# Two transformer blocks: attention, convolution, routed experts, gMLP, feed-forward, final norm

A Trainium2 kernel in raw Bass, and a series of changes to it. Each change is traced through the code, then its result is given.

The kernel builds one list of instructions per engine in `Queues`; every `op` with `inc` set adds 1 to its engine's semaphore, every DMA adds 16 to its own, and `wait` puts the needed `wait_ge` in front of an instruction. Weights arrive as slabs on the SP queue, and each reuse of a slot waits for the previous slab's `released` token. The PE multiplies into eight PSUM banks whose last reader is kept in `free[b]`, while ACT and DVE evacuate the banks and, with Pool, split operands into high and low parts and apply norms and gates. The first block computes the modulation vectors with `mod_slab` and `mod_late`, then attention, convolution and experts. The first block ends with `combine(7, ...)`, where `squares` gathers a plain and a weighted sum of squares so that two successive norms can be formed from `rs1` and `rs2`.

## The inputs

The reference program's inputs, by name, type and shape:

~~~text
x: float32 [1, 512, 1024]
c: float32 [1, 1024]
ctx: float32 [1, 256, 1024]
c_ctx: float32 [1024]
w_mod: float32 [1, 1024, 6144]
b_mod: float32 [1, 6144]
norm1_g: float32 [1, 1024]
w_in: float32 [1, 1024, 6656]
attn_sink: float32 [1, 4, 4]
conv_w: float32 [1, 3, 1024]
w_proj_attn: float32 [1, 1024, 1024]
w_proj_conv: float32 [1, 1024, 1024]
w_out: float32 [1, 1024, 1024]
norm2_g: float32 [1, 1024]
w_router: float32 [1, 1024, 16]
w_exp_gate: float32 [1, 16, 1024, 1024]
w_exp_up: float32 [1, 16, 1024, 1024]
w_exp_down: float32 [1, 16, 1024, 1024]
final_norm_g: float32 [1024]
positions_2: int32 [1, 512]
mix_norm_g_2: float32 [1, 1024]
w_in_2: float32 [1, 1024, 5888]
gmlp_norm_g_2: float32 [1, 768]
w_spatial_2: float32 [1, 4, 128, 128]
b_spatial_2: float32 [1, 4, 128]
w_branch_a_2: float32 [1, 768, 1024]
w_branch_b_2: float32 [1, 256, 1024]
w_out_2: float32 [1, 1024, 1024]
ffn_norm_g_2: float32 [1, 1024]
w_up_2: float32 [1, 1024, 5632]
conv_w_2: float32 [1, 3, 2816]
conv_b_2: float32 [1, 2816]
w_down_2: float32 [1, 2816, 1024]
final_norm_g_2: float32 [1024]
~~~

## The kernel

This version passes the check below. Parts that the changes do not touch are left out, as marked.

~~~python
from contextlib import ExitStack
import numpy as np
import concourse.bass as bass
from concourse import mybir
P = 128
T = 512
D = 1024
L = 256
NE = 16
CAP = 64
FF = 2816
F32 = mybir.dt.float32
F32R = mybir.dt.float32r
BF16 = mybir.dt.bfloat16
I32 = mybir.dt.int32
ALU = mybir.AluOpType
ACT = mybir.ActivationFunctionType
AX = mybir.AxisListType
TWO_PI_INV = 0.15915494309189535
MAGIC = 12582912.0
C_COS, C_SIN, C_IOTA, C_FREQ, C_SIGN, C_ID = 0, 512, 1024, 1088, 1089, 1090
C_END = C_ID + 128
M_PREV, M_NEXT, M_ID = 0, 128, 256
M_END1 = 384
M2_0, M2_1, M2_2 = 0, 516, 644
M_END2 = 772
def two_pi_parts():
    parts, rest = [], 2.0 * np.pi
    for shift in (9, 21, 33):
        p = np.floor(rest * 2.0**shift) / 2.0**shift
        parts.append(float(p))
        rest -= p
    parts.append(float(np.float32(rest)))
    return parts
class Queues:
    def __init__(self, nc, ctx):
        self.nc = nc
        self.eng = {"pe": nc.tensor, "act": nc.scalar, "dve": nc.vector, "pool": nc.gpsimd, "sp": nc.sync}
        self.items = {k: [] for k in self.eng}
        self.sem = {k: ctx.enter_context(nc.semaphore(f"s_{k}")) for k in ("pe", "act", "dve", "pool")}
# ... lines 41 to 44 left out
    def wait(self, e, tokens):
        for t in tokens:
# ... lines 47 to 51 left out
            name, sem, value = t
            if self.seen[e].get(name, 0) >= value:
                continue
            self.seen[e][name] = value
            self.items[e].append(lambda sem=sem, value=value, e=e: self.eng[e].wait_ge(sem, value))
    def op(self, e, fn, *tokens, inc=True):
        self.wait(e, tokens)
        if inc:
            self.count[e] += 1
            sem = self.sem[e]
            self.items[e].append(lambda: fn(self.eng[e]).then_inc(sem, 1))
            return (e, sem, self.count[e])
        self.items[e].append(lambda: fn(self.eng[e]))
        return None
    def new_sem(self, name):
        return [name, self.ctx.enter_context(self.nc.semaphore(name)), 0]
    def dma(self, e, out, in_, s, *tokens):
        self.wait(e, tokens)
        s[2] += 16
        value, sem = s[2], s[1]
        self.items[e].append(lambda: self.eng[e].dma_start(out, in_).then_inc(sem, 16))
        return (s[0], sem, value)
    def load(self, out, in_, token):
        self.items["sp"].append(lambda: self.eng["sp"].dma_start(out, in_).then_inc(token[1], 16))
    def emit(self, e):
        for f in self.items[e]:
            f()
def build(nc, a, out):
    with ExitStack() as top:
        q = Queues(nc, top)
        sc = ExitStack()
        def sb(name, cols, dt=F32, stack=top, parts=P):
            return stack.enter_context(nc.sbuf_tensor(name, [parts, cols], dt))
        ps = top.enter_context(nc.psum_tensor("ps", [P, 8 * 512], F32))
        def bank(b, lo=0, hi=512):
            return ps[:, b * 512 + lo:b * 512 + hi]
        free = {b: None for b in range(8)}
        def mm(o, l, r, start, stop, *tokens, inc=False):
            return q.op("pe", lambda e: e.matmul(o, l, r, start=start, stop=stop, skip_group_check=True),
                        *tokens, inc=inc)
        def tr(o, i, ident, *tokens, inc=False):
            return q.op("pe", lambda e: e.transpose(o, i, ident), *tokens, inc=inc)
        def act(o, i, f, *tokens, bias=None, scale=None, accum=None):
            kw = {}
            if bias is not None:
                kw["bias"] = bias
            if scale is not None:
                kw["scale"] = scale
            if accum is not None:
                kw["accum_out"] = accum
            return q.op("act", lambda e: e.activation(o, i, f, **kw), *tokens)
        def tt(o, x, y, op, *tokens, e="dve"):
            return q.op(e, lambda g: g.tensor_tensor(o, x, y, op), *tokens)
        def ts(o, x, s1, s2, op0, op1, *tokens, e="dve"):
            return q.op(e, lambda g: g.tensor_scalar(o, x, s1, s2, op0, op1), *tokens)
        def ts1(o, x, s1, op0, *tokens, e="dve"):
            return q.op(e, lambda g: g.tensor_scalar(o, x, s1, None, op0), *tokens)
        def stt(o, x, s, y, op0, op1, *tokens):
            return q.op("dve", lambda g: g.scalar_tensor_tensor(o, x, s, y, op0, op1), *tokens)
        def cp(o, x, *tokens, e="dve"):
            return q.op(e, lambda g: g.tensor_copy(o, x), *tokens)
        NS = 4
# ... lines 114 to 139 left out
        def rows(w, k0, nk, c0, nc_):
            return w[k0 * P:(k0 + nk) * P, c0:c0 + nc_].rearrange("(k p) n -> p k n", p=P)
# ... lines 142 to 144 left out
        def prepare(s):
            for _ in s.steps:
                pass
# ... lines 148 to 164 left out
        def advance():
            soon[:] = [g for g in soon if next(g, soon) is not soon]
        def ahead(s):
            prepare(s)
            k = plan.index(s)
            if k + 1 < len(plan) and slabs.index(plan[k + 1]) <= slabs.index(s) + 3:
                prepare(plan[k + 1])
        lb = {"banks": [0, 1], "n": 0}
        def next_bank():
            b = lb["banks"][lb["n"] % len(lb["banks"])]
            lb["n"] += 1
            return b
        late = []
        def flush():
            run = late[:]
            late.clear()
            for f in run:
                f()
        def lin_t(*args):
            for _ in lin_steps(*args):
                pass
        def lin_wide(s, hh, hl, N, evac, *tokens):
# ... lines 187 to 201 left out
            for m in range(nm):
                free[bs[m]] = evac(m, bank(bs[m], 0, N), done[m - nm])
        def lin_steps(parts, hh, hl, N, evac, *tokens):
            nm = parts[0].cols // P
            tot = sum(s.nk for s in parts)
# ... lines 207 to 233 left out
        def lin_units(s, hh, hl, N, evac, *tokens):
# ... lines 235 to 240 left out
            for m in range(s.cols // P):
# ... lines 242 to 244 left out
                for k in range(s.nk):
                    g = [t[k] if isinstance(t, dict) else t for t in tokens]
                    mm(o, hi[:, k, c], hh[:, k, 0:N], k == 0, False, free[b], tok, *g)
                    mm(o, hi[:, k, c], hl[:, k, 0:N], False, False)
                    t = mm(o, lo[:, k, c], hh[:, k, 0:N], False, k == s.nk - 1, inc=k == s.nk - 1)
                    if k == s.nk - 1:
                        wfree[i] = t
                        free[b] = evac(m, o, t)
                        flush()
                    if k % 2:
                        advance()
                        if near and s not in early and m == 0 and k == 1:
                            soon.append(plan[n].steps)
                        yield
        def lin_n(s, hh, hl, toks, evac, *tokens):
            ahead(s)
            hi, lo, tok, i = s.split
            for n, cols in enumerate(toks):
                b = next_bank()
                o = bank(b, 0, s.cols)
                for k in range(s.nk):
                    w = (free[b], tok) if k == 0 else ()
                    g = [t[k] if isinstance(t, dict) else t for t in tokens]
                    mm(o, hh[:, k, cols], hi[:, k, :], k == 0, False, *w, *g)
                    mm(o, hl[:, k, cols], hi[:, k, :], False, False)
                    t = mm(o, hh[:, k, cols], lo[:, k, :], False, k == s.nk - 1, inc=k == s.nk - 1)
                free[b] = evac(n, o, t)
            wfree[i] = t
        cst = sb("cst", C_END)
        vrow = sb("vrow", 128)
        acc2 = sb("acc2", 512)
        vrow2 = acc2[:, 0:128]
        vt1 = sb("vt1", 112)
        vt2 = sb("vt2", 112)
        sink = sb("sink", 16)
        ones = sb("ones", 128)
        onesrow = sb("onesrow", 512)
        epst = sb("epst", 1)
        halfpi = sb("halfpi", 1)
        cT = sb("cT", 16)
        modT = sb("modT", 96)
        gA1 = sb("gA1", 8)
        gAc = sb("gAc", 8)
        gA2 = sb("gA2", 8)
        mrow = sb("mrow", 256, parts=2)
        small = sb("small", 192)
        tb = sb("tb", 1540)
        state["tb"] = None
        X = sb("X", 4096)
        x_d = nc.dram_tensor("x_spill", (P, 4096), F32, kind="Internal").ap()
        s_sp = q.new_sem("s_sp")
        Xv = X[:, :].rearrange("p (c t) -> p c t", t=T)
        s_cst = q.new_sem("s_cst")
        s_id = q.new_sem("s_id")
        s_snk = q.new_sem("s_snk")
        s_vec = q.new_sem("s_vec")
        s_vec2 = q.new_sem("s_vec2")
        s_x = q.new_sem("s_x")
        s_ctx = q.new_sem("s_ctx")
        s_mask = q.new_sem("s_mask")
        s_out = q.new_sem("s_out")
        ident = cst[:, C_ID:C_ID + 128]
        sc1 = ExitStack()
        KR = sb("KR", 8192, F32R, sc1)
        M = sb("M", 4096, F32, sc1)
        A = sb("A", 4096, F32, sc1)
        V = sb("V", 1536, F32, sc1)
        tb2 = sb("tb2", 1024, F32, sc1)
        tbr = sb("tbr", 512, F32R, sc1)
        mk = sb("mk", M_END1, BF16, sc1)
        wsp[:] = [[sb(f"wsp{i}{h}", 2048, F32R, sc1) for h in "hl"] for i in range(2)]
        H = sb("H", 8192, F32R, sc1)
        Hh = H[:, 0:4096].rearrange("p (c t) -> p c t", t=T)
        Hl = H[:, 4096:8192].rearrange("p (c t) -> p c t", t=T)
        def vec_rows(s, dst, *vs):
            r = 0
            t = None
            for v in vs:
                n = v.shape[0]
                t = q.dma("act", dst[r:r + n, :], v, s)
                r += n
            return t
        def r128(v):
            return v.rearrange("(a p) -> a p", p=P)
        s_c = q.new_sem("s_c")
        crow = acc2[:, 128:256]
        t_cc = vec_rows(s_c, crow, r128(a["c"][0]), r128(a["c_ctx"]))
        t_id = q.dma("act", ident, a["const_a"][:, C_ID:C_ID + 128], s_id)
        t_vec = vec_rows(s_vec, vrow, r128(a["b_mod"][0]), r128(a["norm1_g"][0]),
                         r128(a["norm2_g"][0]), r128(a["final_norm_g"]),
                         a["conv_w"][0].rearrange("k (a p) -> (k a) p", p=P))
        ctok = A[:, 2048:4096].rearrange("p (a d) -> p a d", d=D)
        xtok = M[:, :].rearrange("p (a d) -> p a d", d=D)
        t_ctx = q.dma("act", ctok, a["ctx"][0].rearrange("(a p) d -> p a d", p=P), s_ctx)
        t_x = q.dma("act", xtok, a["x"][0].rearrange("(a p) d -> p a d", p=P), s_x)
        t_vec2 = vec_rows(s_vec2, vrow2, r128(a["mix_norm_g_2"][0]), r128(a["ffn_norm_g_2"][0]),
                          r128(a["final_norm_g_2"]),
                          a["conv_w_2"][0].rearrange("k (a p) -> (k a) p", p=P), r128(a["conv_b_2"][0]))
        t_cst = q.dma("act", cst[:, 0:C_ID], a["const_a"][:, 0:C_ID], s_cst)
        t_sink = q.dma("act", sink[:, :],
                       a["attn_sink"].rearrange("o g j -> o (g j)").to_broadcast([P, 16]), s_snk)
        t_mask = q.dma("pool", mk[:, :], a["const_b"], s_mask)
        t_ones = q.op("pool", lambda e: e.memset(ones[:, :], 1.0 / D))
        t_eps = q.op("pool", lambda e: e.memset(epst[:, :], 1e-6))
        t_onesrow = q.op("pool", lambda e: e.memset(onesrow[:, :], 1.0))
        t_c0 = tr(bank(1, 0, 16), crow[0:16, :], ident[0:16, 0:16], t_id, t_cc, inc=True)
        bmod = vt1[:, 0:48]
        n1g, n2g, fng = vt1[:, 48:56], vt1[:, 56:64], vt1[:, 64:72]
        cw = vt1[:, 72:96]
        cTv = cT[:, :].rearrange("p (k w) -> p k w", w=2)
        t_c = act(cTv[:, :, 0], bank(1, 0, 8), ACT.Silu, t_c0)
        t_c = free[1] = act(cTv[:, :, 1], bank(1, 8, 16), ACT.Silu, t_c0)
        t_vt = {}
        def vectors():
            t = tr(bank(0, 0, 96), vrow[0:96, :], ident[0:96, 0:96], t_vec, free[0], inc=True)
            t_vt["t"] = free[0] = cp(vt1[:, 0:96], bank(0, 0, 96), t)
        modv = modT[:, :].rearrange("p (c w) -> p c w", w=2)
        def mod_slab(s, n):
            b = next_bank()
            for k in range(8):
                t = mm(ps[0:2, b * 512:b * 512 + 256], cTv[:, k, :], s.raw[:, k, :], k == 0, k == 7,
                       *((free[b], t_c, s.token) if k == 0 else ()), inc=k == 7)
            s.released = t
            if not t_vt:
                vectors()
            t = cp(mrow[:, :], ps[0:2, b * 512:b * 512 + 256], t, state.get("mrow"))
            for h in range(2):
                t2 = tr(bank(b, 256 + 2 * h, 258 + 2 * h), mrow[:, h * P:(h + 1) * P], ident[0:2, 0:2], t,
                        inc=h == 1)
            state["mrow"] = t2
            for h in range(2):
                c = 2 * n + h
                t = ts1(modv[:, c, :], bank(b, 256 + 2 * h, 258 + 2 * h), bmod[:, c:c + 1], ALU.add, t2, t_vt["t"])
            free[b] = t
            return t
        sums = []
        def mod_late(s, n):
            i = n % 2
            o = acc2[:, i * 256:i * 256 + 256]
            t = ts1(o, s.raw[:, 0, :], cTv[:, 0, 0:1], ALU.mult, s.token, t_c, state.get(("acc2", i)))
            for k in range(1, 8):
                t = stt(o, s.raw[:, k, :], cTv[:, k, 0:1], o, ALU.mult, ALU.add, t)
                if k == 7:
                    s.released = t
                if k % 2:
                    yield
            def pe():
                for h in range(2):
                    t2 = mm(bank(5, 256 + h, 257 + h), o[:, h * P:(h + 1) * P], onesrow[:, 0:1], True, True, t,
                            free[5], t_onesrow, inc=h == 1)
                state[("acc2", i)] = t2
                state["mod"] = tt(modv[:, 2 * n:2 * n + 2, 0], bank(5, 256, 258), bmod[:, 2 * n:2 * n + 2], ALU.add,
                                  t2, free[5])
                free[5] = [state["mod"], free[5]] if free[5] else state["mod"]
            sums.append(pe)
        def to_t(src, ntile, dst, t_in):
            for c in range(8):
                b = next_bank()
                for i in range(ntile):
                    t = tr(bank(b, i * P, (i + 1) * P), src[:, i, c * P:(c + 1) * P], ident,
                           *((free[b], t_in, t_id) if i == 0 else ()), inc=i == ntile - 1)
                if c % 2:
                    t = cp(dst[:, c, :], bank(b, 0, ntile * P), t)
                else:
                    t = act(dst[:, c, :], bank(b, 0, ntile * P), ACT.Copy, t)
                t_dst[c] = free[b] = t
        class Norm:
            def __init__(self, b, acc, N=T, weights=None, bufs=None, e="dve", after=None):
                self.b, self.N, self.g, self.n, self.e = b, N, weights, 0, e
                self.acc = acc
                self.bufs = bufs or [tb[:, 0:512], tb[:, 512:1024]]
                after = after or state["tb"]
                self.tok = {0: after, 1: after}
                self.sum = after
            def add(self, c, x, *tokens):
                i = self.n % 2
                o = self.acc if self.n == 0 else self.bufs[i][:, 0:self.N]
                sc_ = None if self.g is None else self.g[:, c:c + 1]
                t = act(o, x, ACT.Square, *tokens, self.sum if self.n == 0 else self.tok[i], scale=sc_)
                self.square, self.squared = o, t
                if self.n:
                    t = self.tok[i] = tt(self.acc, self.acc, o, ALU.add, t, self.sum, e=self.e)
                self.sum = t
                self.n += 1
            def mean(self):
                self.last = mm(bank(self.b, 0, self.N), ones[:, :], self.acc, True, True, self.sum, t_ones,
                               free[self.b], inc=True)
                return self.last
            def root(self, rs, mean=True):
                if mean:
                    self.mean()
                t = act(rs, bank(self.b, 0, self.N), ACT.Sqrt, self.last, t_eps, bias=epst[:, :])
                free[self.b] = t
                self.done = q.op("dve", lambda e: e.reciprocal(rs, rs), t)
                self.rs = rs
        def apply(norm, src, gA, evac, *tokens, dst=None):
            N = norm.N
            last = {0: norm.tok[0], 1: norm.tok[1]}
            for c in range(8):
                o = dst[:, c, :] if dst is not None else tb[:, (c % 2) * 512:(c % 2) * 512 + N]
                t = stt(o, src[:, c, 0:N], gA[:, c:c + 1], norm.rs, ALU.mult, ALU.mult, norm.done, *tokens,
                        last[c % 2])
                state["apply"] = t
                last[c % 2] = evac(c, o, t)
            state["tb"] = [last[0], last[1]]
        def split_to(hh, hl, done, gB=None, after=None):
            def f(c, o, t):
                N = o.shape[-1]
                if gB is not None:
                    t = act(o, o, ACT.Identity, t, bias=gB[:, c:c + 1])
                t1 = act(hh[:, c, 0:N], o, ACT.Copy, t, after)
                t2 = tt(hl[:, c, 0:N], o, hh[:, c, 0:N].bitcast(F32), ALU.subtract, t, t1, after, e="pool")
                done[c] = t2
                return t2
            return f
        w_mod, w_in = a["w_mod"][0], a["w_in"][0]
        s_mod = [slab(rows(w_mod, 0, 8, 256 * n, 256), 8, 256) for n in range(8)]
        def sp_slab(w, k0, nk, c0, ncols=256):
            s = slab(rows(w, k0, nk, c0, ncols), nk, ncols)
            plan.append(s)
            return s
# ... lines 466 to 468 left out
        def q_slab(g, m):
            s_q[g, m] = sp_slab(w_in, 0, 8, 256 * g + P * m, P)
        def mod2_slab():
            n = 8 + len(s_mod2)
            s_mod2.append(slab(rows(w_mod, 0, 8, 256 * n, 256), 8, 256))
        q_slab(0, 0)
        for g in range(4):
            q_slab(g, 1)
            for j in (0, 2, 1):
                mod2_slab()
                if j == 1 and g < 3:
                    q_slab(g + 1, 0)
                s_conv[g, j] = sp_slab(w_in, 0, 8, 1536 + 1024 * j + 256 * g)
            mod2_slab()
        s_gc = [(sp_slab(w_in, 0, 8, 5632 + 256 * n), sp_slab(a["w_proj_conv"][0], 0, 8, 256 * n)) for n in range(4)]
        s_ga = [(sp_slab(w_in, 0, 8, 4608 + 256 * n), sp_slab(a["w_proj_attn"][0], 0, 8, 256 * n)) for n in range(4)]
        s_wo = [sp_slab(a["w_out"][0], 0, 8, 256 * n) for n in range(4)]
        ctxT = A[:, 0:2048].rearrange("p (c t) -> p c t", t=L)
        lb["banks"] = [1, 2, 3]
        for n in range(2):
            mod_slab(s_mod[n], n)
        t_dst = {}
        to_t(ctok, 2, ctxT, t_ctx)
        t_ctxT = dict(t_dst)
        nctx = Norm(6, tb2[:, 0:L], L)
        for c in range(8):
            nctx.add(c, ctxT[:, c, :], t_ctxT[c])
            if c % 4 == 3:
                mod_slab(s_mod[2 + c // 4], 2 + c // 4)
        nctx.root(tb2[:, 0:L])
        state["tb"] = [nctx.tok[0], nctx.tok[1]]
        to_t(xtok, 4, Xv, t_x)
        t_xT = dict(t_dst)
        nx = Norm(7, tb[:, 1024:1536])
        for c in range(8):
            nx.add(c, Xv[:, c, :], t_xT[c])
            if c % 2:
                t_mod = mod_slab(s_mod[4 + c // 2], 4 + c // 2)
        nx.root(tb[:, 1024:1536])
        state["tb"] = [nx.tok[0], nx.tok[1]]
        sh1, csh1 = modv[:, 0:8, 0], modv[:, 0:8, 1]
        t = stt(gA1[:, :], modv[:, 8:16, 0], 1.0, n1g, ALU.add, ALU.mult, t_mod)
        t_gA = stt(gAc[:, :], modv[:, 8:16, 1], 1.0, n1g, ALU.add, ALU.mult, t_mod)
        t = tr(bank(5, 0, 112), vrow2[0:112, :], ident[0:112, 0:112], t_vec2, inc=True)
        t_vt2 = cp(vt2[:, :], bank(5, 0, 112), t)
        free[5] = t_vt2
        mixg, ffng, fin2g = vt2[:, 0:8], vt2[:, 8:16], vt2[:, 16:24]
# ... lines 516 to 518 left out
        t_ch = {}
        nctx.tok = nx.tok
        apply(nctx, ctxT, gAc, split_to(Hh, Hl, t_ch, csh1), t_gA)
        t_nctx = state["apply"]
        Kh = KR[:, 0:2048].rearrange("p (g t) -> p g t", t=T)
        Kl = KR[:, 2048:4096].rearrange("p (g t) -> p g t", t=T)
        KCh = KR[:, 4096:5120].rearrange("p (g t) -> p g t", t=L)
        KCl = KR[:, 5120:6144].rearrange("p (g t) -> p g t", t=L)
        Q = KR[:, 6144:8192].rearrange("p (i t) -> p i t", t=T)
        Vx = V[:, 0:1024].rearrange("p (a n) -> p a n", n=256)
        Vc = V[:, 1024:1536].rearrange("p (a n) -> p a n", n=256)
        def twice(src, hi, lo, m, N, t):
            tr_ = tbr[:, 0:N]
            t0 = act(tr_, src, ACT.Copy, t, state.get("tbr"))
            for par in range(2):
                g = 2 * m + par
# ... lines 535 to 541 left out
        def ev_ck(m, o, t):
            s = tb[:, 0:L]
            t = act(s, o, ACT.Copy, t, state["tb"])
            state["tb"] = twice(s, KCh, KCl, m, L, t)
            t_kc.append(state["tb"])
            return t
        lin_wide(s_ck, Hh, Hl, L, ev_ck, t_ch)
        def ev_cv(n, o, t):
            return cp(Vc[:, n, :], o, t)
# ... lines 551 to 560 left out
        def rope(o, t, cos, sin, mask, after):
            u, w = tb2[:, 0:512], tb2[:, 512:1024]
            t1 = q.op("dve", lambda e: e.stream_shuffle(w, o, mask), t, after)
            t2 = tt(u, o, cos, ALU.mult, t, t_cst, after)
            t3 = tt(w, w, sin, ALU.mult, t1, t_cst, e="pool")
            t4 = tt(u, u, w, ALU.add, t2, t3, e="pool")
            return u, t4, t2
        t_kx = []
        def ev_k(m, o, t):
            u, t4, t2 = rope(o, t, cosT, sinT, half_turn, state.get("tb2"))
            state["tb2"] = twice(u, Kh, Kl, m, T, t4)
            t_kx.append(state["tb2"])
            return t2
# ... lines 574 to 587 left out
        def scores(g, b, jj, t_q):
            lo_, hi_ = max(0, b - 1) * P, min(4, b + 2) * P
            W = hi_ - lo_
# ... lines 591 to 680 left out
            def ev_u(m, o, t):
                t_u[m] = act(us[:, m, :], o, ACT.Copy, t, t_tb0, prev.get(("z", m)))
                return t_u[m]
# ... lines 684 to 693 left out
            def ev_b(m, o, t):
                c = 2 * g + m
                t_y[c] = tt(yf[:, c, :], yf[:, c, :], o, ALU.mult, t, prev[("s", m)])
                return t_y[c]
# ... lines 698 to 704 left out
        def q_units(g, m):
            def ev_q(_, o, t):
                u, t4, t2 = rope(o, t, cosT, sinT, half_turn, state.get("tb2"))
                def parts():
                    yield
                    t0 = act(tbr[:, :], u, ACT.Copy, t4, state.get("tbr"), scale=0.125)
# ... lines 711 to 726 left out
        def mods():
            for n in range(16):
                yield from mod_late(s_mod2[n], 8 + n)
# ... lines 730 to 787 left out
                def ev_g(m, o, t):
                    t_g[m] = act(sg[:, m, :], o, ACT.Sigmoid, t, state.get("tb"), prev.get(("sg", m)))
                    return t_g[m]
                def ev_p(m, o, t):
                    t, prev[("sg", m)] = put(2 * n + m, o, sg[:, m, :], t, t_g[m])
                    return t
# ... lines 794 to 798 left out
        def put_first(c, o, s, t, tg):
            t_m[c] = tt(Mv[:, c, :], o, s, ALU.mult, t, tg, t_conv)
            return t_m[c], t_m[c]
# ... lines 802 to 811 left out
        def split_m(c):
            t1 = act(Hh[:, c, :], Mv[:, c, :], ACT.Copy, state["h_done"], t_m[c])
            t_mh[c] = tt(Hl[:, c, :], Mv[:, c, :], Hh[:, c, :].bitcast(F32), ALU.subtract, t1)
# ... lines 815 to 849 left out
        def put_second(c, o, s, t, tg):
            t = tt(s, o, s, ALU.mult, t, tg)
            for _ in range(4):
                next(trig_steps, None)
            t_m[c] = tt(Mv[:, c, :], Mv[:, c, :], s, ALU.add, t)
            if c > 5:
                split_m(c)
            return t, t_m[c]
        def last_gate():
            state["h_done"] = wfree[s_ga[3][0].split[3]]
            for c in range(6):
                split_m(c)
# ... lines 862 to 869 left out
        HT = sb("HT", 8192, F32R, sc2)
# ... lines 871 to 877 left out
        XE = sb("XE", 4096, F32, sc2)
        G = sb("G", 2048, F32R, sc2)
        hs = sb("hs", 1024, F32, sc2)
        hT = sb("hT", 1024, F32, sc2)
        Y = sb("Y", 2048, F32, sc2)
        gr = sb("gr", 512, F32, sc2)
        GT = sb("GT", 1024, F32, sc2)
# ... lines 885 to 896 left out
        def xslab(w, k0):
            slot, after = turns[xn["n"] % len(turns)]
            xn["n"] += 1
            return slab(rows(w, k0, 2, 0, 1024), 2, 1024, pool=[slot], after=after)
# ... lines 901 to 934 left out
            def ev_o(m, o, t):
                c = 2 * n + m
                t_X[c] = stt(Xv[:, c, :], o, g1c[:, c:c + 1], Xv[:, c, :], ALU.mult, ALU.add, t, t_reload)
                n2.add(c, Xv[:, c, :], t_X[c])
                late.append(lambda: turn_x(c))
                return t_X[c]
# ... lines 941 to 996 left out
        def onehot(o, e0, ne, *tokens):
            return tt(o, iota.unsqueeze(1).unsqueeze(1).to_broadcast([P, 4, ne, 64]),
                      slt3[:, :, e0:e0 + ne].unsqueeze(3).to_broadcast([P, 4, ne, 64]), ALU.is_equal, t_slt, *tokens)
# ... lines 1000 to 1031 left out
            def pe():
                for i in range(4):
                    t = tr(bank(7, i * P, (i + 1) * P), gr[:, i * P:(i + 1) * P], ident, t0, free[7], inc=i == 3)
                gr_st["free"] = t
                gated[pr] = free[7] = cp(GT[:, (pr % 2) * 512:(pr % 2) * 512 + 512], bank(7), t, last_p1,
                                         gr_st.get(pr - 2))
# ... lines 1038 to 1091 left out
        def combine(pr, bs=(7,), hook=None):
            for c in range(8):
                b = bs[c % len(bs)]
                t = mm(bank(b), Yv[pr % 2][:, c * P:(c + 1) * P], GT[:, (pr % 2) * 512:(pr % 2) * 512 + 512], True, True,
                       t_Y[pr], gated[pr], free[b],
                       inc=True)
                free[b] = t_X2[c] = stt(Xv[:, c, :], bank(b), g2c[:, c:c + 1], Xv[:, c, :], ALU.mult, ALU.add, t)
                flush()
                if hook:
                    hook(c)
            Y_free[pr % 2] = gr_st[pr] = t
# ... lines 1103 to 1121 left out
        H = sb("H2", 8192, F32R, sc3)
        Hh = H[:, 0:4096].rearrange("p (c t) -> p c t", t=T)
        Hl = H[:, 4096:8192].rearrange("p (c t) -> p c t", t=T)
        def sp3(w, k0, nk, c0, ncols=256):
            s = slab(rows(w, k0, nk, c0, ncols), nk, ncols, pool=slots)
            plan.append(s)
            return s
# ... lines 1129 to 1141 left out
        for half in range(2):
            o0 = 1408 * half
            ups = []
            for n in range(6):
                w = 256 if n < 5 else 128
                ups.append((sp3(wup, 0, 8, o0 + 256 * n, w), sp3(wup, 0, 8, FF + o0 + 256 * n, w)))
            s_up.append(ups)
            s_dn.append([(sp3(wdn, 11 * half, 6, 256 * n), sp3(wdn, 11 * half + 6, 5, 256 * n)) for n in range(4)])
        state["tb"] = [sil_free[0], sil_free[1]]
        nf = Norm(0, tb[:, 1024:1536], e="pool")
        wacc = onesrow[:, :]
        fsq = small[:, 112:120]
        t_fsq = tt(fsq, fng, fng, ALU.mult)
        wsum = [t_slo, t_fsq]
        t_Xr = {}
        behind, wdone = [], {}
        def squares(c):
            for f in behind:
                f()
            behind.clear()
            nf.tok[c % 2] = [nf.tok[c % 2], wdone.get(c - 2)]
            if c == 1:
                nf.sum = [nf.sum, wdone[0]]
            nf.add(c, Xv[:, c, :], t_X2[c])
            sq, t_sq = nf.square, nf.squared
            def weighted():
                if c:
                    wsum[:] = [stt(wacc, sq, fsq[:, c:c + 1], wacc, ALU.mult, ALU.add, t_sq, wsum[:])]
                else:
                    wsum[:] = [ts1(wacc, sq, fsq[:, c:c + 1], ALU.mult, t_sq, wsum[:])]
                wdone[c] = wsum[0]
            behind.append(weighted)
            t_Xr[c] = t_sq
        combine(7, (7, 4, 2, 3), squares)
        behind[0]()
        t_p2 = Y_free[1]
        state["tb"] = [nf.tok[0], nf.tok[1], wsum[0]]
        nf.tok = {0: state["tb"], 1: state["tb"]}
        rs1, rs2 = tb[:, 1024:1536], onesrow[:, :]
        next(s_u[0].steps)
        t_wm = mm(bank(1), ones[:, :], wacc, True, True, wsum, t_ones, free[1], inc=True)
        nf.mean()
        v = hs[:, 0:512]
        t = ts(v, bank(0), 1e-6, 1e-12, ALU.mult, ALU.add, nf.last, hs_free[0], hs_free[1])
        t = free[1] = tt(rs2, v, bank(1), ALU.add, t, t_wm)
        t = act(rs2, rs2, ACT.Sqrt, t)
        next(s_u[0].steps)
        t_rs2 = q.op("dve", lambda e: e.reciprocal(rs2, rs2), t)
        p2 = [t_p2, t_X2[7], nf.last, t_rs2]
        last_slot = {}
        lb["banks"] = [0, 1, 2, 3, 4, 5, 6, 7]
        gg = gA1
        t_gg = tt(gg[:, :], fng, mixg, ALU.mult, t_rs2)
        t_h = {}
        nf.rs, nf.done = rs2, t_rs2
        prepare(s_u[0])
        apply(nf, Xv, gg, split_to(Hh, Hl, t_h, after=p2), t_gg)
        t = free[0] = act(rs1, bank(0), ACT.Sqrt, nf.last, t_eps, bias=epst[:, :])
        def first_norm():
            t_rs1 = q.op("dve", lambda e: e.reciprocal(rs1, rs1), t_s1)
            for c in range(8):
                yield
                t_N[c] = stt(Xv[:, c, :], Xv[:, c, :], fng[:, c:c + 1], rs1, ALU.mult, ALU.mult, t_app, t_Xr[c],
                             t_rs1)
        t_s1, t_app, t_N = t, state["apply"], {}
        norm_steps = first_norm()
        scm = ExitStack()
        M2 = sb("M2", 4096, F32, scm)
        Mv = M2[:, :].rearrange("p (c t) -> p c t", t=T)
        scy = ExitStack()
        yah = sb("yah", 3072, F32R, scy)
        yal = sb("yal", 3072, F32R, scy)
        yahv = yah[:, :].rearrange("p (c t) -> p c t", t=T)
        yalv = yal[:, :].rearrange("p (c t) -> p c t", t=T)
        scg = ExitStack()
        ug = sb("ug", 3072, F32, scg)
        vg = sb("vg", 3072, F32, scg)
        gb = sb("gb", 768, F32, scg)
        ws = sb("ws", 512, F32, scg)
        wsT = sb("wsT", 512, F32, scg)
        bs = sb("bs", 512, F32, scg)
        s_g = q.new_sem("s_g")
        t_gl = q.dma("act", gb[:, :], a["gmlp_norm_g_2"].to_broadcast([P, 768]), s_g, p2)
        t_gl = q.dma("act", ws[:, :].rearrange("p (g s) -> p g s", s=P), a["w_spatial_2"][0].rearrange("g t s -> t g s"), s_g)
        t_gl = q.dma("act", bs[:, :], a["b_spatial_2"].rearrange("o g t -> o (g t)").to_broadcast([P, 512]), s_g)
        t_ws = []
        for g in range(4):
# ... lines 1229 to 1235 left out
            def ev_gu(m, o, t):
                c = 2 * n + m
                t_u[c] = act(ugv[:, c, :], o, ACT.Gelu, t, p2)
                return t_u[c]
            if n:
                lin_t([s_u[n]], Hh, Hl, T, ev_gu, t_h)
            else:
                lin_wide(s_u[n], Hh, Hl, T, ev_gu, t_h)
        b = next_bank()
        for g in range(4):
            t = tr(bank(b, g * P, (g + 1) * P), ws[:, g * P:(g + 1) * P], ident, t_ws[g], free[b], inc=g == 3)
        t_wsT = cp(wsT[:, :], bank(b), t, p2)
        free[b] = t_wsT
        t_v = {}
        for n in range(3):
            def ev_gv(i, o, t):
                next(norm_steps, None)
                t_v[i] = act(vgv[:, i, 256 * n:256 * n + 256], o, ACT.Gelu, t, p2)
                return t_v[i]
            lin_n(s_va[n], Hh, Hl, [slice(i * P, (i + 1) * P) for i in range(4)], ev_gv, t_h)
        for _ in norm_steps:
            pass
        rv = small[:, 80:84]
        t_vn = {}
        for i in range(4):
            t = act(tb[:, 0:768], vgv[:, i, :], ACT.Square, t_v[i], state["tb"], accum=rv[:, i:i + 1])
            t = ts(rv[:, i:i + 1], rv[:, i:i + 1], 1.0 / 768, 1e-6, ALU.mult, ALU.add, t)
            t = act(rv[:, i:i + 1], rv[:, i:i + 1], ACT.Sqrt, t)
            t = q.op("dve", lambda e, i=i: e.reciprocal(rv[:, i:i + 1], rv[:, i:i + 1]), t)
            t_vn[i] = stt(vgv[:, i, :], vgv[:, i, :], rv[:, i:i + 1], gb[:, :], ALU.mult, ALU.mult, t, t_gl)
        t_ya = {}
        tbf = {}
        for c in range(6):
            b = next_bank()
            pieces = {0: [(0, 128, 0)], 1: [(0, 64, 0), (64, 64, 1)], 2: [(0, 128, 1)]}[c % 3]
            for i in range(4):
                for p0, np_, dg in pieces:
                    g = 2 * (c // 3) + dg
                    o = ps[p0:p0 + np_, b * 512 + i * P:b * 512 + (i + 1) * P]
                    t = mm(o, vgv[:, i, c * P + p0:c * P + p0 + np_], wsT[:, g * P:(g + 1) * P], True, True,
                           free[b], t_vn[i], t_wsT, inc=i == 3)
            o = tb[:, (c % 2) * 512:(c % 2) * 512 + 512]
            tm = []
            for p0, np_, dg in pieces:
                g = 2 * (c // 3) + dg
                r = slice(p0, p0 + np_)
                tm.append(tt(o[r, :].rearrange("p (i t) -> p i t", t=P), bank(b)[r, :].rearrange("p (i t) -> p i t", t=P),
                             bs[r, g * P:(g + 1) * P].unsqueeze(1).to_broadcast([np_, 4, P]), ALU.add, t, t_gl,
                             t_vn[3], tbf.get(c % 2)))
            free[b] = tm
            t0 = tbf[c % 2] = tt(ugv[:, c, :], ugv[:, c, :], o, ALU.mult, tm, t_u[c])
# ... lines 1287 to 1289 left out
        scg.close()
        prev.clear()
        t_m = {}
        def put_a(c, o, s, t, tg):
            t_m[c] = tt(Mv[:, c, :], o, s, ALU.mult, t, tg, p2)
            return t_m[c], t_m[c]
# ... lines 1296 to 1299 left out
        m2_d = nc.dram_tensor("m2_spill", (P, 4096), F32, kind="Internal").ap()
        t_xs = q.dma("act", x_d, X[:, :], s_sp, [t_N[c] for c in range(8)], t_reload)
        t_ms = q.dma("act", m2_d, M2[:, :], s_sp, [t_m[c] for c in range(8)])
        scm.close()
        t_gm = [t_gm, t_ms]
# ... lines 1305 to 1326 left out
        def rope2(o, t):
            w, u = tb[:, 0:512], tb[:, 512:1024]
            t1 = q.op("dve", lambda e: e.stream_shuffle(w, o, turn8), t, ropes["tb"], t_gm)
            t2 = tt(u, o, cos2, ALU.mult, t, ropes["tb"], t_cs)
            t3 = tt(w, w, sin2, ALU.mult, t1, t_sn, e="pool")
            t4 = tt(u, u, w, ALU.add, t2, t3, e="pool")
            return u, t4, t2
# ... lines 1334 to 1349 left out
        def queries(g, o, t):
            u, t4, t2 = rope2(o, t)
            def parts():
                yield
                t0 = act(tbr2[:, :], u, ACT.Copy, t4, ropes["tbr"], t_gm, scale=0.125)
# ... lines 1355 to 1366 left out
        def keys(g, o, t):
            u, t4, t2 = rope2(o, t)
            def parts():
                yield
                t0 = act(tbr2[:, :], u, ACT.Copy, t4, ropes["tbr"], t_gm)
# ... lines 1372 to 1385 left out
        def scores2(r, jj):
# ... lines 1387 to 1402 left out
            S_ = [ps[:, 1024:1792], ps[:, 1792:2560]]
# ... lines 1404 to 1415 left out
        def normalise2(r, t_pn):
            for i in range(2):
                n = 6 * (r % 2) + i
                su = small[:, 100 + n:101 + n]
                t = q.op("dve", lambda e, su=su: e.reciprocal(su, su), t_pn[i])
                t_pn[i] = ts1(ppv[r % 2][:, i, :], ppv[r % 2][:, i, :], su, ALU.mult, t)
            return t_pn
# ... lines 1423 to 1449 left out
        def gates1():
            for n in range(4):
                def ev(m, o, t):
                    c = 2 * n + m
                    t_sg1[c] = act(sg1[:, c, :], o, ACT.Sigmoid, t, t_xs)
                    return t_sg1[c]
                yield from lin_units(s_g1[n], Hh, Hl, T, ev)
# ... lines 1457 to 1503 left out
        MH = sb("MH", 8192, F32R, scm)
# ... lines 1505 to 1508 left out
        def put_b(c, o, t):
            s_ = sg1[:, c, :]
            t0 = tt(s_, o, s_, ALU.mult, t, t_sg1[c])
            t = tt(s_, Mv[:, c, :], s_, ALU.add, t0, t_mr)
            t1 = act(mh[:, c, :], s_, ACT.Copy, t, p3)
            t_mh[c] = tt(ml[:, c, :], s_, mh[:, c, :].bitcast(F32), ALU.subtract, t1, p3, e="pool")
            return t0
# ... lines 1516 to 1522 left out
            def ev_o2(m, o, t):
                c = 2 * n + m
                t_X3[c] = tt(Xv[:, c, :], o, Xv[:, c, :], ALU.add, t, t_reload)
                n3.add(c, Xv[:, c, :], t_X3[c])
                return t_X3[c]
# ... lines 1528 to 1575 left out
                def ev_d(m, o, t):
                    c = 2 * n + m
                    t_X3[c] = tt(Xv[:, c, :], o, Xv[:, c, :], ALU.add, t, state["apply"])
                    if half:
                        n4.add(c, Xv[:, c, :], t_X3[c])
                    return t_X3[c]
# ... lines 1582 to 1587 left out
        def ev_last(c, o, t):
            t_F[c] = t
            return t_F[c]
# ... lines 1591 to 1604 left out
        for s in slabs:
            toks = [s.after] if s.after else []
            if s.prev is not None:
                toks.append(s.prev.released)
                assert s.prev.released is not None
            q.wait("sp", [t for t in toks if t is not None])
            dst = s.slot[0][:, 0:s.nk * s.cols].rearrange("p (k n) -> p k n", n=s.cols)
            q.load(dst, s.src, s.token)
        for i, c0, te in tk_out:
            c = slice(c0 * P, c0 * P + 512)
            t = q.dma("sp", out[0, i * P:(i + 1) * P, c], ov[:, i, c], s_out, te)
        q.wait("sp", [t])
        block = top.enter_context(nc.Block())
        @block.sync
        def _(e):
            q.emit("sp")
        @block.scalar
        def _(e):
            q.emit("act")
        @block.vector
        def _(e):
            q.emit("dve")
        @block.gpsimd
        def _(e):
            q.emit("pool")
        @block.tensor
        def _(e):
            q.emit("pe")
def constants():
# ... lines 1634 to 1637 left out
    ar, ac = row[:, None] * inv[None], col[:, None] * inv[None]
    ang = np.concatenate([ar, ar, ac, ac], -1).astype(f)
    cos, sin = np.cos(ang).astype(f), np.sin(ang).astype(f)
    sign = np.where(np.arange(64) % 32 < 16, f(-1), f(1))
    a = np.zeros((P, C_END), f)
    a[:, C_COS:C_COS + 512] = np.tile(cos.T, (2, 1))
    a[:, C_SIN:C_SIN + 512] = np.tile((sin * sign).T, (2, 1))
    a[:, C_IOTA:C_IOTA + 64] = np.arange(1, 65, dtype=f)
    inv2 = (f(500000.0) ** (-np.arange(0, 16, 2, dtype=f) / f(16))).astype(f)
    for p in range(P):
        d = p % 64
        if d < 16:
            a[p, C_FREQ] = inv2[d % 8]
            a[p, C_SIGN] = -1.0 if d < 8 else 1.0
    a[:, C_ID:C_ID + 128] = np.eye(P, dtype=f)
    neg = f(-1e30)
    qi, ki = np.arange(P)[:, None], np.arange(P)[None, :]
    b = np.zeros((P, M_END1), f)
    b[:, M_PREV:M_PREV + P] = np.where(ki >= qi, f(0), neg)
    b[:, M_NEXT:M_NEXT + P] = np.where(ki <= qi, f(0), neg)
    b[:, M_ID:M_ID + P] = np.eye(P, dtype=f)
    c = np.zeros((P, M_END2), f)
    dist = 4 * np.arange(P)[:, None] - (np.arange(515) - 3)[None, :]
    c[:, M2_0:M2_0 + 515] = np.where((dist >= 0) & (dist <= 128), f(0), neg)
    c[:, M2_1:M2_1 + P] = np.where(ki <= qi, f(0), neg)
    c[:, M2_2:M2_2 + P] = np.where((ki <= qi) & (ki % 4 == qi % 4), f(0), neg)
    return {"const_a": a, "const_b": b, "const_c": c}
def kernel(**inputs):
    import concourse.bacc as _bacc
    from concourse.bass_utils import run_bass_kernel_spmd as _run
    nc = _bacc.Bacc("TRN2", target_bir_lowering=False, num_devices=1)
    arrays, aps = {}, {}
    for name, x in list(inputs.items()) + list(constants().items()):
        x = np.ascontiguousarray(x)
        arrays[f"in_{name}"] = x
        aps[name] = nc.dram_tensor(f"in_{name}", x.shape, mybir.dt.from_np(x.dtype), kind="ExternalInput").ap()
    out = nc.dram_tensor("out_0", (1, T, D), F32, kind="ExternalOutput").ap()
# ... lines 1675 to 1678 left out
~~~

## The check

Each version is built for the chip and then run in the instruction-level simulator with its race detector on. The run must end, and the outputs must be finite and agree with the reference within bounds. A version can fail by a data race (a PSUM bank conflict among them), a semaphore race, a deadlock, NaN or inf, wrong values, a read of memory that it has not written, or a refusal by the build. The simulator fills memory that was never written with NaN and refuses most reads of bytes that still belong to an earlier tile.

## Change 1, to the kernel above

~~~diff
--- before.py
+++ after.py
@@ -19,7 +19,8 @@
 TWO_PI_INV = 0.15915494309189535
 MAGIC = 12582912.0
 C_COS, C_SIN, C_IOTA, C_FREQ, C_SIGN, C_ID = 0, 512, 1024, 1088, 1089, 1090
-C_END = C_ID + 128
+C_SEL = C_ID + 128
+C_END = C_SEL + 2
 M_PREV, M_NEXT, M_ID = 0, 128, 256
 M_END1 = 384
 M2_0, M2_1, M2_2 = 0, 516, 644
@@ -286,7 +287,7 @@
         gA1 = sb("gA1", 8)
         gAc = sb("gAc", 8)
         gA2 = sb("gA2", 8)
-        mrow = sb("mrow", 256, parts=2)
+        mrow = sb("mrow", 256)
         small = sb("small", 192)
         tb = sb("tb", 1540)
         state["tb"] = None
@@ -316,20 +317,20 @@
         H = sb("H", 8192, F32R, sc1)
         Hh = H[:, 0:4096].rearrange("p (c t) -> p c t", t=T)
         Hl = H[:, 4096:8192].rearrange("p (c t) -> p c t", t=T)
-        def vec_rows(s, dst, *vs):
+        def vec_rows(s, dst, *vs, e="act"):
             r = 0
             t = None
             for v in vs:
                 n = v.shape[0]
-                t = q.dma("act", dst[r:r + n, :], v, s)
+                t = q.dma(e, dst[r:r + n, :], v, s)
                 r += n
             return t
         def r128(v):
             return v.rearrange("(a p) -> a p", p=P)
         s_c = q.new_sem("s_c")
         crow = acc2[:, 128:256]
-        t_cc = vec_rows(s_c, crow, r128(a["c"][0]), r128(a["c_ctx"]))
-        t_id = q.dma("act", ident, a["const_a"][:, C_ID:C_ID + 128], s_id)
+        t_cc = vec_rows(s_c, crow, r128(a["c"][0]), r128(a["c_ctx"]), e="sp")
+        t_id = q.dma("sp", cst[:, C_ID:C_END], a["const_a"][:, C_ID:C_END], s_id)
         t_vec = vec_rows(s_vec, vrow, r128(a["b_mod"][0]), r128(a["norm1_g"][0]),
                          r128(a["norm2_g"][0]), r128(a["final_norm_g"]),
                          a["conv_w"][0].rearrange("k (a p) -> (k a) p", p=P))
@@ -347,30 +348,35 @@
         t_ones = q.op("pool", lambda e: e.memset(ones[:, :], 1.0 / D))
         t_eps = q.op("pool", lambda e: e.memset(epst[:, :], 1e-6))
         t_onesrow = q.op("pool", lambda e: e.memset(onesrow[:, :], 1.0))
-        t_c0 = tr(bank(1, 0, 16), crow[0:16, :], ident[0:16, 0:16], t_id, t_cc, inc=True)
+        t_c0 = tr(bank(4, 0, 16), crow[0:16, :], ident[0:16, 0:16], t_id, t_cc, inc=True)
         bmod = vt1[:, 0:48]
         n1g, n2g, fng = vt1[:, 48:56], vt1[:, 56:64], vt1[:, 64:72]
         cw = vt1[:, 72:96]
         cTv = cT[:, :].rearrange("p (k w) -> p k w", w=2)
-        t_c = act(cTv[:, :, 0], bank(1, 0, 8), ACT.Silu, t_c0)
-        t_c = free[1] = act(cTv[:, :, 1], bank(1, 8, 16), ACT.Silu, t_c0)
+        t_c = act(cTv[:, :, 0], bank(4, 0, 8), ACT.Silu, t_c0)
+        t_c = free[4] = act(cTv[:, :, 1], bank(4, 8, 16), ACT.Silu, t_c0)
         t_vt = {}
+        sel2 = cst[:, C_SEL:C_SEL + 2]
+        t_zero = [q.op("dve", lambda e, b=b: e.memset(ps[0:98, b * 512:b * 512 + 256], 0.0)) for b in (1, 2, 3)]
         def vectors():
             t = tr(bank(0, 0, 96), vrow[0:96, :], ident[0:96, 0:96], t_vec, free[0], inc=True)
             t_vt["t"] = free[0] = cp(vt1[:, 0:96], bank(0, 0, 96), t)
         modv = modT[:, :].rearrange("p (c w) -> p c w", w=2)
         def mod_slab(s, n):
             b = next_bank()
-            for k in range(8):
-                t = mm(ps[0:2, b * 512:b * 512 + 256], cTv[:, k, :], s.raw[:, k, :], k == 0, k == 7,
-                       *((free[b], t_c, s.token) if k == 0 else ()), inc=k == 7)
+            for k2 in range(2):
+                for j in range(4):
+                    k = 2 * j + k2
+                    t = mm(ps[32 * j:32 * j + 2, b * 512:b * 512 + 256], cTv[:, k, :], s.raw[:, k, :], k2 == 0,
+                           k2 == 1, *((free[b], t_c, t_zero, s.token) if k2 + j == 0 else ()), inc=k2 + j == 4)
             s.released = t
             if not t_vt:
                 vectors()
-            t = cp(mrow[:, :], ps[0:2, b * 512:b * 512 + 256], t, state.get("mrow"))
+            R = 98
+            t = cp(mrow[0:R, :], ps[0:R, b * 512:b * 512 + 256], t, state.get("mrow"))
             for h in range(2):
-                t2 = tr(bank(b, 256 + 2 * h, 258 + 2 * h), mrow[:, h * P:(h + 1) * P], ident[0:2, 0:2], t,
-                        inc=h == 1)
+                t2 = mm(bank(b, 256 + 2 * h, 258 + 2 * h), mrow[0:R, h * P:(h + 1) * P], sel2[0:R, :], True, True,
+                        t, inc=h == 1)
             state["mrow"] = t2
             for h in range(2):
                 c = 2 * n + h
@@ -1183,10 +1189,13 @@
         nf.mean()
         v = hs[:, 0:512]
         t = ts(v, bank(0), 1e-6, 1e-12, ALU.mult, ALU.add, nf.last, hs_free[0], hs_free[1])
+        free[0] = t
         t = free[1] = tt(rs2, v, bank(1), ALU.add, t, t_wm)
         t = act(rs2, rs2, ACT.Sqrt, t)
         next(s_u[0].steps)
         t_rs2 = q.op("dve", lambda e: e.reciprocal(rs2, rs2), t)
+        nf.root(rs1, mean=False)
+        t_rs1 = nf.done
         p2 = [t_p2, t_X2[7], nf.last, t_rs2]
         last_slot = {}
         lb["banks"] = [0, 1, 2, 3, 4, 5, 6, 7]
@@ -1650,6 +1659,8 @@
             a[p, C_FREQ] = inv2[d % 8]
             a[p, C_SIGN] = -1.0 if d < 8 else 1.0
     a[:, C_ID:C_ID + 128] = np.eye(P, dtype=f)
+    for w in range(2):
+        a[w::32, C_SEL + w] = 1.0
     neg = f(-1e30)
     qi, ki = np.arange(P)[:, None], np.arange(P)[None, :]
     b = np.zeros((P, M_END1), f)
~~~

mod_slab now spreads its sums over four PSUM quadrants and folds them through sel2, the c and ident loads move to sp, and nf.root(rs1, mean=False) is called before apply. Two things are to be checked: whether every row of ps[0:98] copied to mrow is finite and correctly weighted by sel2, and whether both Sqrt writes of rs1 are ordered against the reciprocals and bank 0's readers.

`k = 2 * j + k2` runs over 0 to 7 once, and slab sums land on rows `32 * j` and `32 * j + 1`. Each quadrant has one starting matmul, at `k2 == 0`; by the Trainium skill's PSUM page it clears bits only in the quadrants it writes, so the four groups stay separate. The increment at `k2 + j == 4` is the last matmul. The other 90 of 98 rows hold zeros from `t_zero`, which covers banks 1, 2 and 3, all of `lb["banks"]`, or finite data that `to_t` left. `sel2` weights them 0 and rows w, 32 + w, 64 + w, 96 + w by 1. The PE waited for `t_id` before `t_c0`.

`nf.mean()` fills bank 0. ACT's Sqrt of `rs2` waits for the `tt` that needs `v`, so the first Sqrt of `rs1`, queued behind, comes after the DVE read of bank 0. Its reciprocal precedes apply's eight `stt` on DVE. The Copies in `split_to` wait for those higher counts, and the second Sqrt is queued behind them. The last reciprocal waits for `t_s1`.

Verdict: it passes the check.

Result: the version passed the check.

## Change 2, to the kernel above

~~~diff
--- before.py
+++ after.py
@@ -326,13 +326,10 @@
             return t
         def r128(v):
             return v.rearrange("(a p) -> a p", p=P)
-        s_c = q.new_sem("s_c")
-        crow = acc2[:, 128:256]
-        t_cc = vec_rows(s_c, crow, r128(a["c"][0]), r128(a["c_ctx"]))
-        t_id = q.dma("act", ident, a["const_a"][:, C_ID:C_ID + 128], s_id)
-        t_vec = vec_rows(s_vec, vrow, r128(a["b_mod"][0]), r128(a["norm1_g"][0]),
+        t_vec = vec_rows(s_vec, vrow, r128(a["c"][0]), r128(a["c_ctx"]), r128(a["b_mod"][0]), r128(a["norm1_g"][0]),
                          r128(a["norm2_g"][0]), r128(a["final_norm_g"]),
                          a["conv_w"][0].rearrange("k (a p) -> (k a) p", p=P))
+        t_id = q.dma("act", ident, a["const_a"][:, C_ID:C_ID + 128], s_id)
         ctok = A[:, 2048:4096].rearrange("p (a d) -> p a d", d=D)
         xtok = M[:, :].rearrange("p (a d) -> p a d", d=D)
         t_ctx = q.dma("act", ctok, a["ctx"][0].rearrange("(a p) d -> p a d", p=P), s_ctx)
@@ -347,17 +344,15 @@
         t_ones = q.op("pool", lambda e: e.memset(ones[:, :], 1.0 / D))
         t_eps = q.op("pool", lambda e: e.memset(epst[:, :], 1e-6))
         t_onesrow = q.op("pool", lambda e: e.memset(onesrow[:, :], 1.0))
-        t_c0 = tr(bank(1, 0, 16), crow[0:16, :], ident[0:16, 0:16], t_id, t_cc, inc=True)
-        bmod = vt1[:, 0:48]
-        n1g, n2g, fng = vt1[:, 48:56], vt1[:, 56:64], vt1[:, 64:72]
-        cw = vt1[:, 72:96]
+        t = tr(bank(0, 0, 112), vrow[0:112, :], ident[0:112, 0:112], t_id, t_vec, inc=True)
+        t_vt1 = cp(vt1[:, :], bank(0, 0, 112), t)
+        free[0] = t_vt1
+        bmod = vt1[:, 16:64]
+        n1g, n2g, fng = vt1[:, 64:72], vt1[:, 72:80], vt1[:, 80:88]
+        cw = vt1[:, 88:112]
         cTv = cT[:, :].rearrange("p (k w) -> p k w", w=2)
-        t_c = act(cTv[:, :, 0], bank(1, 0, 8), ACT.Silu, t_c0)
-        t_c = free[1] = act(cTv[:, :, 1], bank(1, 8, 16), ACT.Silu, t_c0)
-        t_vt = {}
-        def vectors():
-            t = tr(bank(0, 0, 96), vrow[0:96, :], ident[0:96, 0:96], t_vec, free[0], inc=True)
-            t_vt["t"] = free[0] = cp(vt1[:, 0:96], bank(0, 0, 96), t)
+        t_c = act(cTv[:, :, 0], vt1[:, 0:8], ACT.Silu, t_vt1)
+        t_c = act(cTv[:, :, 1], vt1[:, 8:16], ACT.Silu, t_vt1)
         modv = modT[:, :].rearrange("p (c w) -> p c w", w=2)
         def mod_slab(s, n):
             b = next_bank()
@@ -365,8 +360,6 @@
                 t = mm(ps[0:2, b * 512:b * 512 + 256], cTv[:, k, :], s.raw[:, k, :], k == 0, k == 7,
                        *((free[b], t_c, s.token) if k == 0 else ()), inc=k == 7)
             s.released = t
-            if not t_vt:
-                vectors()
             t = cp(mrow[:, :], ps[0:2, b * 512:b * 512 + 256], t, state.get("mrow"))
             for h in range(2):
                 t2 = tr(bank(b, 256 + 2 * h, 258 + 2 * h), mrow[:, h * P:(h + 1) * P], ident[0:2, 0:2], t,
@@ -374,7 +367,7 @@
             state["mrow"] = t2
             for h in range(2):
                 c = 2 * n + h
-                t = ts1(modv[:, c, :], bank(b, 256 + 2 * h, 258 + 2 * h), bmod[:, c:c + 1], ALU.add, t2, t_vt["t"])
+                t = ts1(modv[:, c, :], bank(b, 256 + 2 * h, 258 + 2 * h), bmod[:, c:c + 1], ALU.add, t2)
             free[b] = t
             return t
         sums = []
@@ -484,7 +477,7 @@
         s_ga = [(sp_slab(w_in, 0, 8, 4608 + 256 * n), sp_slab(a["w_proj_attn"][0], 0, 8, 256 * n)) for n in range(4)]
         s_wo = [sp_slab(a["w_out"][0], 0, 8, 256 * n) for n in range(4)]
         ctxT = A[:, 0:2048].rearrange("p (c t) -> p c t", t=L)
-        lb["banks"] = [1, 2, 3]
+        lb["banks"] = [0, 1, 2, 3]
         for n in range(2):
             mod_slab(s_mod[n], n)
         t_dst = {}
@@ -1196,15 +1189,13 @@
         nf.rs, nf.done = rs2, t_rs2
         prepare(s_u[0])
         apply(nf, Xv, gg, split_to(Hh, Hl, t_h, after=p2), t_gg)
-        t = free[0] = act(rs1, bank(0), ACT.Sqrt, nf.last, t_eps, bias=epst[:, :])
-        def first_norm():
-            t_rs1 = q.op("dve", lambda e: e.reciprocal(rs1, rs1), t_s1)
-            for c in range(8):
-                yield
-                t_N[c] = stt(Xv[:, c, :], Xv[:, c, :], fng[:, c:c + 1], rs1, ALU.mult, ALU.mult, t_app, t_Xr[c],
-                             t_rs1)
-        t_s1, t_app, t_N = t, state["apply"], {}
-        norm_steps = first_norm()
+        nf.root(rs1, mean=False)
+        t_rs1 = nf.done
+        t_N = {}
+        for c in range(8):
+            t_N[c] = stt(Xv[:, c, :], Xv[:, c, :], fng[:, c:c + 1], rs1, ALU.mult, ALU.mult, state["apply"], t_Xr[c],
+                          t_rs1)
+        state["tb"].append(t_N[7])
         scm = ExitStack()
         M2 = sb("M2", 4096, F32, scm)
         Mv = M2[:, :].rearrange("p (c t) -> p c t", t=T)
@@ -1249,12 +1240,9 @@
         t_v = {}
         for n in range(3):
             def ev_gv(i, o, t):
-                next(norm_steps, None)
                 t_v[i] = act(vgv[:, i, 256 * n:256 * n + 256], o, ACT.Gelu, t, p2)
                 return t_v[i]
             lin_n(s_va[n], Hh, Hl, [slice(i * P, (i + 1) * P) for i in range(4)], ev_gv, t_h)
-        for _ in norm_steps:
-            pass
         rv = small[:, 80:84]
         t_vn = {}
         for i in range(4):
~~~

The c rows join vrow, so one transpose through bank 0 fills vt1, mod_slab rotates over four banks, and the first norm runs inline after apply. Two things are to be checked: whether ts1 in mod_slab is ordered after the copy into vt1 without t_vt["t"], and whether the inline writes of Xv come after every read by apply and squares.

`vec_rows` now stacks 8 + 8 + 48 + 8 + 8 + 8 + 24 = 112 rows, the width of `vt1`, and `bmod` at 16:64 is the 48-row part. The copy into `vt1` is `t_vt1`. Both Silu calls wait for it, the first matmul of each slab waits for `t_c`, the copy into `mrow` waits for the matmuls, and the transposes giving `t2` wait for that copy. `ts1` waits for `t2`, so its read of `bmod` stands at the end of a chain that begins with `t_vt1`. The first slab in bank 0 also waits for `free[0] = t_vt1`, and each slab writes and copies the same two rows.

`Xv` is read by the eight `stt` of `apply` on DVE and by one Square per c on ACT. `state["apply"]` is the token of the c = 7 `stt`, so that count is reached after all eight. `t_Xr[c]` is `t_sq`, the Square on `Xv[:, c, :]`. Each inline `stt` waits for both and for `t_rs1`. `nf.root` is called after `apply` has taken `rs2` and `t_rs2`, so it changes nothing there.

Verdict: it passes the check.

Result: the version passed the check.

## Change 3, on top of change 2

~~~diff
--- before.py
+++ after.py
@@ -1147,39 +1147,30 @@
         t_fsq = tt(fsq, fng, fng, ALU.mult)
         wsum = [t_slo, t_fsq]
         t_Xr = {}
-        behind, wdone = [], {}
         def squares(c):
-            for f in behind:
-                f()
-            behind.clear()
-            nf.tok[c % 2] = [nf.tok[c % 2], wdone.get(c - 2)]
-            if c == 1:
-                nf.sum = [nf.sum, wdone[0]]
             nf.add(c, Xv[:, c, :], t_X2[c])
-            sq, t_sq = nf.square, nf.squared
-            def weighted():
-                if c:
-                    wsum[:] = [stt(wacc, sq, fsq[:, c:c + 1], wacc, ALU.mult, ALU.add, t_sq, wsum[:])]
-                else:
-                    wsum[:] = [ts1(wacc, sq, fsq[:, c:c + 1], ALU.mult, t_sq, wsum[:])]
-                wdone[c] = wsum[0]
-            behind.append(weighted)
-            t_Xr[c] = t_sq
+            if c:
+                wsum[:] = [stt(wacc, nf.square, fsq[:, c:c + 1], wacc, ALU.mult, ALU.add, nf.squared, wsum[:])]
+            else:
+                wsum[:] = [ts1(wacc, nf.square, fsq[:, c:c + 1], ALU.mult, nf.squared, wsum[:])]
+            nf.sum = nf.tok[c % 2] = [nf.sum, wsum[0]]
+            t_Xr[c] = nf.squared
         combine(7, (7, 4, 2, 3), squares)
-        behind[0]()
         t_p2 = Y_free[1]
-        state["tb"] = [nf.tok[0], nf.tok[1], wsum[0]]
-        nf.tok = {0: state["tb"], 1: state["tb"]}
+        state["tb"] = [nf.tok[0], nf.tok[1]]
         rs1, rs2 = tb[:, 1024:1536], onesrow[:, :]
         next(s_u[0].steps)
         t_wm = mm(bank(1), ones[:, :], wacc, True, True, wsum, t_ones, free[1], inc=True)
         nf.mean()
         v = hs[:, 0:512]
         t = ts(v, bank(0), 1e-6, 1e-12, ALU.mult, ALU.add, nf.last, hs_free[0], hs_free[1])
+        free[0] = t
         t = free[1] = tt(rs2, v, bank(1), ALU.add, t, t_wm)
         t = act(rs2, rs2, ACT.Sqrt, t)
         next(s_u[0].steps)
         t_rs2 = q.op("dve", lambda e: e.reciprocal(rs2, rs2), t)
+        nf.root(rs1, mean=False)
+        t_rs1 = nf.done
         p2 = [t_p2, t_X2[7], nf.last, t_rs2]
         last_slot = {}
         lb["banks"] = [0, 1, 2, 3, 4, 5, 6, 7]
~~~

squares issues its weighted sum immediately instead of one step later, keeps the tokens in nf.sum and nf.tok, and an additional nf.root(rs1, mean=False) runs before apply. Two things are to be checked: whether every rewrite of nf.acc and the tb buffers waits for the wacc update reading them, and whether bank 0 and rs1 stay valid for the second nf.root.

At c = 0 the Square goes into `nf.acc` and `ts1` reads it; `nf.sum` becomes that Square and `wsum[0]`. The Pool add of c = 1, the first rewrite of `nf.acc`, waits for `self.sum` and so for that read. From c = 1 the Square goes into buffer `c % 2`, read by the Pool add and by the `stt` on `wacc`. `nf.tok[c % 2]` then holds both tokens, and the Square of c + 2 waits for them. After c = 7 the two entries cover steps 6 and 7, which is what `apply` and `state["tb"]` take over.

`nf.mean()` waits for the last `nf.sum` and writes bank 0. The DVE `ts` reads it, and ACT's Sqrt of `rs2` waits for the `tt` behind that `ts`; both later Sqrts of bank 0 stand behind it on ACT. The early reciprocal of `rs1` comes before apply's `stt` on DVE. The Copies in `split_to` wait for these `stt`, and the second root's Sqrt is queued after the Copies. It reads the mean, and `t_rs1` is renewed from its reciprocal before any `t_N` uses it.

Verdict: it passes the check.

Result: the version passed the check.

## Change 4, on top of change 1

~~~diff
--- before.py
+++ after.py
@@ -380,7 +380,7 @@
             state["mrow"] = t2
             for h in range(2):
                 c = 2 * n + h
-                t = ts1(modv[:, c, :], bank(b, 256 + 2 * h, 258 + 2 * h), bmod[:, c:c + 1], ALU.add, t2, t_vt["t"])
+                t = ts1(modv[:, c, :], bank(b, 256 + 2 * h, 258 + 2 * h), bmod[:, c:c + 1], ALU.add, t2)
             free[b] = t
             return t
         sums = []
@@ -1189,13 +1189,10 @@
         nf.mean()
         v = hs[:, 0:512]
         t = ts(v, bank(0), 1e-6, 1e-12, ALU.mult, ALU.add, nf.last, hs_free[0], hs_free[1])
-        free[0] = t
         t = free[1] = tt(rs2, v, bank(1), ALU.add, t, t_wm)
         t = act(rs2, rs2, ACT.Sqrt, t)
         next(s_u[0].steps)
         t_rs2 = q.op("dve", lambda e: e.reciprocal(rs2, rs2), t)
-        nf.root(rs1, mean=False)
-        t_rs1 = nf.done
         p2 = [t_p2, t_X2[7], nf.last, t_rs2]
         last_slot = {}
         lb["banks"] = [0, 1, 2, 3, 4, 5, 6, 7]
~~~

The t_vt["t"] token is dropped from ts1 in mod_slab, and the early nf.root(rs1, mean=False) with its free[0] assignment is removed. Two things are to be checked: whether the tokens left on ts1 still place its read of bmod after the copy into vt1, and whether bank 0 keeps the mean until the remaining Sqrt into rs1 reads it.

In the first call of `mod_slab`, `vectors()` queues the copy into `vt1` on DVE before `cp(mrow[0:R, :], ...)`, so the second has a higher count on the DVE semaphore. The fold through `sel2` on the PE waits for the second copy. With VectorE's queue strict FIFO, as the Trainium skill's PSUM page states, the PE passes only after the copy into `vt1` has counted too. `t2` is the h = 1 fold, and `ts1` waits for it. The read of `bmod` is thus behind the copy through the PE; later slabs come later still on the same queues.

`nf.mean()` writes bank 0 once. `ts(v, bank(0), ...)` reads it on DVE, and the remaining Sqrt reads it on ACT with `nf.last`. This Sqrt is queued behind the Copies of `split_to`, which wait for apply's `stt`, all issued after that `ts`. `apply` issues work for DVE, ACT and Pool only and leaves the mean alone. `free[0]` then takes the Sqrt's token, and `first_norm` waits for it through `t_s1`, so `rs1` has one Sqrt and one reciprocal.

Verdict: it passes the check.

Result: the version passed the check.

## Change 5, on top of change 4

~~~diff
--- before.py
+++ after.py
@@ -380,7 +380,7 @@
             state["mrow"] = t2
             for h in range(2):
                 c = 2 * n + h
-                t = ts1(modv[:, c, :], bank(b, 256 + 2 * h, 258 + 2 * h), bmod[:, c:c + 1], ALU.add, t2)
+                t = ts1(modv[:, c, :], bank(b, 256 + 2 * h, 258 + 2 * h), bmod[:, c:c + 1], ALU.add, t2, t_vt["t"])
             free[b] = t
             return t
         sums = []
@@ -490,7 +490,7 @@
         s_ga = [(sp_slab(w_in, 0, 8, 4608 + 256 * n), sp_slab(a["w_proj_attn"][0], 0, 8, 256 * n)) for n in range(4)]
         s_wo = [sp_slab(a["w_out"][0], 0, 8, 256 * n) for n in range(4)]
         ctxT = A[:, 0:2048].rearrange("p (c t) -> p c t", t=L)
-        lb["banks"] = [1, 2, 3]
+        lb["banks"] = [0, 1, 2, 3]
         for n in range(2):
             mod_slab(s_mod[n], n)
         t_dst = {}
@@ -1160,29 +1160,17 @@
         t_fsq = tt(fsq, fng, fng, ALU.mult)
         wsum = [t_slo, t_fsq]
         t_Xr = {}
-        behind, wdone = [], {}
         def squares(c):
-            for f in behind:
-                f()
-            behind.clear()
-            nf.tok[c % 2] = [nf.tok[c % 2], wdone.get(c - 2)]
-            if c == 1:
-                nf.sum = [nf.sum, wdone[0]]
             nf.add(c, Xv[:, c, :], t_X2[c])
-            sq, t_sq = nf.square, nf.squared
-            def weighted():
-                if c:
-                    wsum[:] = [stt(wacc, sq, fsq[:, c:c + 1], wacc, ALU.mult, ALU.add, t_sq, wsum[:])]
-                else:
-                    wsum[:] = [ts1(wacc, sq, fsq[:, c:c + 1], ALU.mult, t_sq, wsum[:])]
-                wdone[c] = wsum[0]
-            behind.append(weighted)
-            t_Xr[c] = t_sq
+            if c:
+                wsum[:] = [stt(wacc, nf.square, fsq[:, c:c + 1], wacc, ALU.mult, ALU.add, nf.squared, wsum[:])]
+            else:
+                wsum[:] = [ts1(wacc, nf.square, fsq[:, c:c + 1], ALU.mult, nf.squared, wsum[:])]
+            nf.sum = nf.tok[c % 2] = [nf.sum, wsum[0]]
+            t_Xr[c] = nf.squared
         combine(7, (7, 4, 2, 3), squares)
-        behind[0]()
         t_p2 = Y_free[1]
-        state["tb"] = [nf.tok[0], nf.tok[1], wsum[0]]
-        nf.tok = {0: state["tb"], 1: state["tb"]}
+        state["tb"] = [nf.tok[0], nf.tok[1]]
         rs1, rs2 = tb[:, 1024:1536], onesrow[:, :]
         next(s_u[0].steps)
         t_wm = mm(bank(1), ones[:, :], wacc, True, True, wsum, t_ones, free[1], inc=True)
~~~

The t_vt["t"] token returns to ts1, lb["banks"] gains bank 0 for the mod_slab phase, and squares issues its weighted sum without deferral. Two things are to be checked: whether each tb buffer and nf.acc is rewritten only after the wacc update reading it, and whether ps[0:98] in every bank of lb["banks"] holds initialised data and the slab's own sums when copied to mrow.

At c = 0 `ts1` reads `nf.acc`, and `nf.sum` receives `wsum[0]`, so the Pool add of c = 1 rewrites `nf.acc` after that read. From c = 1 each buffer's entry in `nf.tok` holds its Pool add and its `wacc` update, and the Square two steps later waits for both. This place holds.

`lb["n"]` starts at 0, so with `[0, 1, 2, 3]` the first `mod_slab` takes bank 0. `t_zero` covers `b in (1, 2, 3)` only. In bank 0 the matmuls write columns 0:256 on eight rows: 0, 1, 32, 33, 64, 65, 96 and 97. `vectors()` then transposes into `bank(0, 0, 96)`, all partitions but only columns 0:96. `cp(mrow[0:R, :], ps[0:R, b * 512:b * 512 + 256], ...)` reads 98 rows by 256 columns, of which 90 rows by columns 96:256, 14400 elements, were never written. The read of `ps` is refused there.

A second fault lies in the same call: `free[0]` is still None, so the transpose overwrites the slab's sums in columns 0:96 before the copy. On a chip that too gives wrong values, but the comparison of outputs comes only after the refused read.

Verdict: it reads memory that it has not written, or goes out of bounds.

Result: the version read memory that it had not written, or went out of bounds.

~~~text
RuntimeError: Attempt to read data for psum tensor ps (id: 1) accessed memory that's partially uninitialized
~~~
